# A change to a kernel

A Trainium2 kernel in raw Bass. Each change is traced through the code before it is run; then its result is given, and at the end why.

## The inputs

From the reference program:

~~~python
D_MODEL = 1024
BATCH = 1
SEQ = 1024
DEPTH = 1
CHUNK = 64
MIX_WIDTH = D_MODEL
POOL_WIDTH = MIX_WIDTH // 2
POOL_WINDOWS = (2, 4, 8, 16)
POOL_GROUPS = len(POOL_WINDOWS)
POOL_GROUP_DIM = POOL_WIDTH // POOL_GROUPS
HGRN_WIDTH = MIX_WIDTH - POOL_WIDTH
HGRN_EXPAND = 128
HGRN_HEADS = HGRN_WIDTH // HGRN_EXPAND
HGRN_DK = HGRN_EXPAND
HGRN_DV = HGRN_WIDTH // HGRN_HEADS
IN_COLS = POOL_WIDTH + 4 * HGRN_WIDTH
D_FF = 2816
CONV_WIDTH = 3
LN_EPS = 1e-5
RMS_EPS = 1e-6
ALPHA = (2.0 * DEPTH) ** 0.25
BETA = (8.0 * DEPTH) ** -0.25
_first_inputs = first_inputs
_narrow_inputs = first_inputs
MIX_WIDTH_2 = D_MODEL
ATTN_WIDTH = MIX_WIDTH_2 // 2
CONV_WIDTH_2 = MIX_WIDTH_2 - ATTN_WIDTH
HEAD_DIM = 64
N_ATTN_HEADS = ATTN_WIDTH // HEAD_DIM
N_CONV_GROUPS = CONV_WIDTH_2 // HEAD_DIM
CONV_KERNEL = 31
D_FF_2 = 4 * D_MODEL
Q_BLOCK = 128
EPS = 1e-6
IN_COLS_2 = 3 * ATTN_WIDTH + 2 * CONV_WIDTH_2 + N_ATTN_HEADS
_first_inputs_2 = second_inputs
CTX_LEN = 256
G_A = 4
def setup_inputs(seed=0):
    out = dict(first_inputs(seed))
    for name, value in second_inputs(seed + 1).items():
        if name != "x":
            out[name + "_2"] = value
    for name, value in third_inputs(seed + 2).items():
        if name != "x":
            out[name + "_3"] = value
    return out
def setup_inputs(seed=0):
    import zlib
    import numpy as np
    out = dict(_drawn_inputs(seed))
    spreads = {}
    factors = {}
    for name, (base, spread) in spreads.items():
        noise = np.random.default_rng([zlib.crc32(name.encode()), seed]).standard_normal(out[name].shape)
        drawn = base * np.exp(spread * noise) if base else spread * noise
        out[name] = __import__('jax').numpy.asarray(drawn.astype(out[name].dtype))
    for name, factor in factors.items():
        out[name] = (out[name] * factor).astype(out[name].dtype)
    return out
~~~

## The kernel

This version passes the check below. Parts that the changes do not touch are left out, as marked.

~~~python
from contextlib import ExitStack, contextmanager
import numpy as np
import concourse.bass as bass
from concourse import mybir
from concourse.alu_op_type import AluOpType as ALU
ACT = mybir.ActivationFunctionType
F32 = mybir.dt.float32
F32R = mybir.dt.float32r
AX_X = mybir.AxisListType.X
ds = bass.ds
P = 128
D = 1024
T = 1024
KT = D // P
HALF = 512
# ... lines 16 to 21 left out
CTX = 256
# ... lines 23 to 40 left out
class Core:
    def __init__(self, nc, ctx, inputs, out):
        self.nc, self.inp, self.out = nc, inputs, out
        def sb(name, shape, dt=F32):
            return ctx.enter_context(nc.sbuf_tensor(name, shape, dt))
# ... lines 46 to 49 left out
        self.X = over("residual", 0, [P, KT, T])
        self.H = over("gemm_input", 8, [P, KT, T])
        self.M = over("mixer", 16, [P, 20, T])
        self.T = over("scratch", 36, [P, 4, T])
        self.W = over("weight_slots", 40, [P, 4, SLAB])
        self.XR = over("residual_r", 0, [P, KT, T], F32R)
        self.HR = over("gemm_input_r", 8, [P, KT, T], F32R)
# ... lines 57 to 59 left out
        self.PW = over("pairs", 36, [P, 12, T])
        self.PWR = over("pairs_r", 36, [P, 12, T], F32R)
# ... lines 62 to 72 left out
        self.ones_d = sb("ones_d", [P, P])
# ... lines 74 to 80 left out
        self.gate_bias = sb("gate_bias", [P, 8])
        self.gate_tmp = sb("v_rstd", [P, 8])
        self.row_par = sb("row_params", [P, 4])
        self.logit_rows, self.max_in = self.rows[64:68, 0:T], self.rows[96:100, 0:T]
# ... lines 85 to 94 stand in the diff
        return self.par[:, at + j:at + j + n]
    def mask(self, level):
        return self.masks[:, level:level + 1, :].to_broadcast([P, NC_, P])
    @contextmanager
    def stage(self, *names):
        nc = self.nc
        self.stages += 1
        sems = [nc.alloc_semaphore(name=f"{n}_{self.stages}") for n in names]
# ... lines 103 to 120 left out
    def load_pair(self, sp, slot, dst, name, i):
        src = self.inp[name][i * P:(i + 1) * P, :].rearrange("p (a n) -> p a n", n=T)
        sp.dma_start(dst, src).then_inc(self.landed[slot], 16)
# ... lines 124 to 151 left out
def block1_mix(c, prefetch):
    M, H, PS, S = c.M, c.H, c.PS, c.small
    V = M[:, 16:20, :].rearrange("p a (b n) -> p (a b) n", n=HALF)
    halves = [slice(n * HALF, (n + 1) * HALF) for n in range(2)]
# ... lines 156 to 158 left out
    Wl, E = [c.T[:, 0, :], c.T[:, 1, :]], [c.T[:, 2, :], c.T[:, 3, :]]
# ... lines 160 to 187 left out
    before = {what: rounds[i - 2] if i >= 2 else None for i, what in enumerate(rounds)}
# ... lines 189 to 194 left out
    with c.stage("products", "drained", "hi_ready", "lo_ready", "w_hi", "w_lo", "pieces", "masks_set", "bounds", "exps", "chain",
# ... lines 196 to 243 left out
        def _(pe):
            def bank_free(what):
                if free_at[what]:
                    pe.wait_ge(drained, free_at[what])
            def unit(p, n, ks=range(KT), x_waits=False):
                if ks[0] == 0:
                    pe.wait_ge(w_lo, p + 1)
                    bank_free((p, n))
                for k in ks:
                    w = [c.WR[:, 2 * (p % 2) + x, k * P:(k + 1) * P] for x in range(2)]
                    out = PS[:, bank[p, n], :]
                    if x_waits:
                        pe.wait_ge(lo_ready, n * KT + k + 1)
                    pe.matmul(out, w[0], c.HR[:, k, halves[n]], start=k == 0, stop=False)
                    pe.matmul(out, w[0], c.XR[:, k, halves[n]], start=False, stop=False)
                    mm = pe.matmul(out, w[1], c.HR[:, k, halves[n]], start=False, stop=k == KT - 1)
                if ks[-1] == KT - 1:
                    mm.then_inc(products, 1)
# ... lines 262 to 284 left out
            def pair_free(what):
                prev = before[what]
# ... lines 287 to 377 left out
        def _(act):
            def drain(p, n, how):
                act.wait_ge(products, at[p, n])
                act.activation(target[p][:, halves[n]], PS[:, bank[p, n], :], how).then_inc(drained, 1)
# ... lines 382 to 385 left out
            def drain_pooled(count):
                for _ in range(count):
# ... lines 388 to 390 left out
                    act.activation(H[:, g, halves[n]], PS[:, bank[what], :], ACT.Identity,
                                   scale=c.vec("pool_scale", g)).then_inc(drained, 1)
# ... lines 393 to 512 left out
        def _(dve):
# ... lines 514 to 546 left out
            def sums(h):
                dve.wait_ge(logf, h + 1)
                dve.wait_ge(keys_ready, h + 1)
                dve.tensor_tensor_scan(bb(h), reset, lagged[h % 2], 0.0, ALU.mult, ALU.add).then_inc(summed, 1)
# ... lines 551 to 645 left out
            for h in range(4):
# ... lines 647 to 684 left out
                else:
                    dve.wait_ge(products, at[fill[-1]])
                    for g in range(3):
                        gate(g)
                if h == 3:
                    low_mix(range(0, 4))
                    dve.wait_ge(weight_hi, 1)
                    dve.tensor_tensor(c.PWR[:, 4, :], c.PW[:, 4, :], c.PWR[:, 5, :].bitcast(F32), ALU.subtract).then_inc(weight_lo, 1)
                    low_mix(range(4, 7))
                normalize(h)
            gate(3)
    for slot in range(2):
# ... lines 697 to 703 stand in the diff
        self.s = {name: s.get(name + f"_{n}") for name in NORM_SEMS}
# ... lines 705 to 711 stand in the diff
        self.acc0, self.mean0 = sum(4 if b.whole else 7 for b in of), len(of)
        self.split0 = 8 * sum(b.kind != "x" for b in before)
        self.half = slice(n * HALF, (n + 1) * HALF)
        self.acc = self.rstd = c.norm_half(n)
        mean, total = banks or (n, 2 + n)
        self.mean_bank, self.sum_bank = c.PS[:, mean, :], c.PS[:, total, :]
    def wait(self, eng, name, value):
        if name not in self.carried:
            eng.wait_ge(self.s[name], value)
    def x(self, k):
        return self.c.X[:, k, self.half]
    def work(self, k):
        return (self.c.X if self.kind in ("x", "both") else self.c.H)[:, k, self.half]
    def hi(self, k):
        return (self.c.XR if self.kind == "next" else self.c.MR)[:, k, self.half]
    def sq(self, k):
        if self.squares_in is not None:
            return self.squares_in[:, k // 2, (k % 2) * HALF:(k % 2 + 1) * HALF]
        return self.c.norm_half(2 + k)
# ... lines 731 to 737 stand in the diff
            dve.wait_ge(before.s["sums_done"], before.q + 1)
        dve.tensor_tensor(self.sq(2 * j), self.x(2 * j), self.x(2 * j + 1), ALU.add).then_inc(self.s["acc"], 1)
    def whole_mean(self, pe):
        for j in range(4):
            pe.wait_ge(self.s["acc"], self.acc0 + j + 1)
            mm = pe.matmul(self.mean_bank, self.c.ones_d[:, :], self.sq(2 * j), start=j == 0, stop=j == 3)
        mm.then_inc(self.s["mean_done"], 1)
    def sums(self, pe):
        for j in range(4):
            if j >= self.paired:
                pe.wait_ge(self.s["paired"], 4 * self.q + j + 1 - self.paired)
            mm = pe.matmul(self.sum_bank, self.c.ones_d[:, :], self.sq(2 * j), start=j == 0, stop=j == 3)
        mm.then_inc(self.s["sums_done"], 1)
    def add(self, eng, k, ready=None):
        if self.centred and k:
            if ready is not None:
                eng.wait_ge(*ready)
            if k >= 2:
                eng.wait_ge(self.s["acc"], self.acc0 + k - 1)
            eng.tensor_tensor(self.acc, self.x(0) if k == 1 else self.acc, self.x(k), ALU.add).then_inc(self.s["acc"], 1)
    def centre(self, dve, ks=range(KT)):
        if self.centred:
            if ks[0] == 0:
                self.wait(dve, "mean_done", self.mean0 + 1)
            for k in ks:
                dve.tensor_tensor(self.work(k), self.x(k), self.mean_bank, ALU.subtract).then_inc(self.s["centred"], 1)
    def pairs(self, eng, js=range(4)):
        for j in js:
            self.wait(eng, "squared", 8 * self.q + 2 * j + 2)
            eng.tensor_tensor(self.sq(2 * j), self.sq(2 * j), self.sq(2 * j + 1), ALU.add).then_inc(self.s["paired"], 1)
    def scale(self, dve, k):
        if k == 0:
            self.wait(dve, "rstd_ready", self.q + 1)
        if self.centred and not self.lean:
            dve.tensor_tensor(self.work(k), self.work(k), self.rstd, ALU.mult).then_inc(self.s["scaled"], 1)
        else:
            dve.scalar_tensor_tensor(out=self.work(k), in0=self.work(k) if self.centred else self.x(k), scalar=self.g(k),
                                     in1=self.rstd, op0=ALU.mult, op1=ALU.mult).then_inc(self.s["scaled"], 1)
    def low(self, dve, k):
        if self.centred and not self.lean:
            dve.wait_ge(self.s["applied"], self.applied0 + k + 1)
        else:
            dve.wait_ge(self.s["scaled"], 8 * self.q + k + 1)
        dve.wait_ge(self.s["hi_ready"], self.split0 + k + 1)
        if self.lean:
            dve.scalar_tensor_tensor(out=self.c.HR[:, k, self.half], in0=self.work(k), scalar=self.b(k),
                                     in1=self.hi(k).bitcast(F32), op0=ALU.add, op1=ALU.subtract).then_inc(self.s["lo_ready"], 1)
            return
        dve.tensor_tensor(self.c.HR[:, k, self.half], self.work(k), self.hi(k).bitcast(F32),
                          ALU.subtract).then_inc(self.s["lo_ready"], 1)
    def scale_low(self, dve, lag, between=None):
        for k in range(KT + lag):
            if k < KT:
                self.scale(dve, k)
# ... lines 792 to 795 left out
    def squares(self, act, ks=range(KT)):
        if self.prev is not None and ks[0] == 0:
            act.wait_ge(self.prev.s["sums_done"], self.prev.q + 1)
        for k in ks:
            if self.centred:
                act.wait_ge(self.s["centred"], self.full0 + k + 1)
# ... lines 802 to 807 stand in the diff
        act.activation(self.rstd, self.sum_bank, ACT.Ln, bias=self.eps).then_inc(self.s["logs"], 1)
        act.wait_ge(self.s["logs"], self.q + 1)
        act.activation(self.rstd, self.rstd, ACT.Exp, scale=-0.5).then_inc(self.s["rstd_ready"], 1)
    def apply(self, act, ks=range(KT)):
        for k in ks:
            hi = self.hi(k)
            if self.spilled is not None and k % 4 == 0:
                act.wait_ge(self.spilled[k // 4], 16)
            if self.centred or self.kind != "x":
                act.wait_ge(self.s["scaled"], 8 * self.q + k + 1)
            if not self.centred:
                if self.kind != "x":
                    act.activation(hi, self.work(k), ACT.Copy).then_inc(self.s["hi_ready"], 1)
                continue
            if self.lean:
                act.activation(hi, self.work(k), ACT.Identity, bias=self.b(k)).then_inc(self.s["hi_ready"], 1)
                continue
            if self.kind != "x":
                act.activation(hi, self.work(k), ACT.Identity, scale=self.g(k), bias=self.b(k)).then_inc(self.s["hi_ready"], 1)
                act.wait_ge(self.s["hi_ready"], self.split0 + k + 1)
            act.activation(self.work(k), self.work(k), ACT.Identity, scale=self.g(k),
                           bias=self.b(k)).then_inc(self.s["applied"], 1)
SIDE_SEMS = ("cond_ready", "ctx_in", "ctx_out", "ctx_mean", "ctx_centred", "ctx_sq", "ctx_sums", "ctx_log", "ctx_rstd",
             "ctx_scaled", "ada_a", "ada_b", "gemv", "summed", "ada_kept", "ada_step")
class ContextSide:
    FIRST, GROUPS, BOTH = 3, 12, 4
    def __init__(self, c):
        flat = lambda a: a.rearrange("p a b -> p (a b)")
        ctx = lambda a: flat(a).rearrange("p (k n) -> p k n", n=CTX)
        self.c = c
        self.x, self.sq = ctx(c.norm_tiles[0]), ctx(c.norm_tiles[1][:, 0:2, :])
        self.rstd = c.norm_tiles[1][:, 2, 0:CTX]
        self.part = [a.rearrange("p a (b n) -> p (a b) n", n=HALF) for a in (c.norm_tiles[0], c.norm_tiles[1][:, 0:2, :])]
        self.acc = [c.norm_tiles[1][:, 2, 0:HALF], c.norm_tiles[1][:, 2, HALF:]]
# ... lines 842 to 884 left out
NORM_SEMS = ("acc", "mean_done", "centred", "squared", "paired", "sums_done", "logs", "rstd_ready", "scaled", "hi_ready",
# ... lines 886 to 891 left out
def chain_stage(c, w_out, up, down, N, first, last, mix_scale=None, mix_gate=None, conv=False, bias=None, gate=None, alpha=None,
                x_affine=None, mix_src=None, prefetch=(), store=None, side=None, follow=None, lead=None):
    KD = 1 if conv else 2
    E = N - 1
    X, PS = c.X, c.PS
# ... lines 897 to 900 left out
    halves = [slice(n * HALF, (n + 1) * HALF) for n in range(2)]
    two = len(first) == 2
    mix_src = mix_src or (lambda k: c.H[:, k, :])
    units = [(0, 0), (1, 0), (0, 1), (1, 1)] + [(ch, n) for ch in range(2, E - 1) for n in range(2)]
# ... lines 905 to 907 left out
    half_at = counted(units)
    downs = [(ch, n) for ch in range(E - 1) for n in range(2)] + [(E, 0), (E, 1)]
    down_at = counted([(ch, n, m) for ch, n in downs for m in range(KT)])
# ... lines 911 to 940 left out
    unused = () if conv else ("tail_kept", "padded", "zeroed", "tap_done", "conv_done", "gelu_done", "prod_done")
    names = tuple(name for name in CHAIN_SEMS if name not in unused) + tuple(f"{name}_{n}" for name in NORM_SEMS for n in range(2))
    c.follow_at = seen[0]
    if side is not None:
        names += SIDE_SEMS
# ... lines 946 to 952 stand in the diff
            side.s = s
        if attention:
            lead.s = s
        (split_hi, split_ready, mix_hi, mix_lo, wo_done, wo_drained, x_scaled, up_done, up_drained, tail_kept, padded, zeroed,
         tap_done, conv_done, gelu_done, prod_done, hid_hi, hid_sq, hid_ready, down_done, down_drained) = [s.get(name) for name in CHAIN_SEMS]
        A, prev = [[], []], None
        for n in range(2):
            for spec in first:
                prev = HalfNorm(c, s, n, spec, A[n], prev, lambda k, n=n: (wo_drained, 8 * n + k + 1))
                A[n].append(prev)
        B, F = [], None
        for n in range(2):
            spread = dict(banks=(0, 0), squares_in=c.M[:, 12:16, :]) if follow is not None and n and not conv else {}
            prev = HalfNorm(c, s, n, last, A[n], prev, lambda k, n=n: (down_drained, down_at[E, n, k]), **spread)
            B.append(prev)
            if follow is not None and n == 0:
                F = HalfNorm(c, s, 0, follow, A[0] + [prev], prev,
                             lambda k, b=prev: (b.s["applied"], b.applied0 + k + 1))
        @block.sync
        def _(sp):
            def load_down(ch):
                if conv:
                    sp.dma_start(tiles_of("down", ch)[0], c.inp[down][ch * P:(ch + 1) * P, :]).then_inc(c.landed[2 + ch % 2], 16)
# ... lines 976 to 990 left out
            for ch in range(2, N):
# ... lines 992 to 996 left out
                if side is not None and ch == 4:
                    sp.wait_ge(s["ctx_scaled"], 1)
                    side.load(sp, 0, 0)
                    sp.dma_start(c.ctx_norm.rearrange("p (k n) -> p k n", n=CTX), side.sq).then_inc(s["ctx_out"], 16)
# ... lines 1001 to 1007 left out
                if conv:
                    sp.wait_ge(down_done, down_at[ch - 2, 1, 7])
                    load_down(ch)
                else:
# ... lines 1012 to 1014 left out
                    sp.wait_ge(down_done, down_at[ch - 2, 1, 7])
                    load_down(ch - 1)
            if side is not None:
                sp.wait_ge(up_done, up_at[E, 1, 1])
                sp.dma_start(c.PW[:, 8:10, :], c.ctx_norm.rearrange("p (a n) -> p a n", n=T)).then_inc(c.ctx_landed, 16)
                sp.wait_ge(c.ctx_landed, 16)
            if follow is not None and conv:
                sp.wait_ge(up_done, up_at[E - 1, 1, 1])
                c.load_pair(sp, 0, c.PW[:, 4:8:2, :], "w_in_2", 0)
                sp.wait_ge(up_done, up_at[E, 1, 1])
                c.load_pair(sp, 1, c.PW[:, 8:12:2, :], "w_in_2", 1)
                c.load_pair(sp, 2, c.M[:, 12:16:2, :], "w_in_2", 2)
# ... lines 1027 to 1034 stand in the diff
                sp.dma_start(c.spill[:, :, halves[0]], X[:, :, halves[0]]).then_inc(s["spilled"], 16)
                sp.wait_ge(s["spilled"], 16)
            if prefetch:
                sp.wait_ge(down_done, 8 * len(downs))
                prefetch_after(c, sp, None, 0, prefetch)
            if store is not None:
                for n in range(2):
                    for e in range(2):
                        sp.wait_ge(B[n].s["applied"], B[n].applied0 + 4 * e + 4)
                        sp.dma_start(c.out[:, 4 * e:4 * e + 4, halves[n]],
                                     X[:, 4 * e:4 * e + 4, halves[n]]).then_inc(store[2 * n + e], 16)
# ... lines 1046 to 1048 left out
        def _(pe):
            def mix_waits(n):
                return {k: (mix_lo, left_at[n, k]) for k in range(KT) if (n, k) in left_at}
            def unit(out, w_lo, w_hi, n, ready=None, middle=None):
                for k in range(KT):
                    if middle is not None and k == KT // 2:
                        middle(pe)
                    at = slice(k * P, (k + 1) * P)
                    if ready is not None and k in ready:
                        pe.wait_ge(*ready[k])
                    pe.matmul(out, w_hi[:, at], c.MR[:, k, halves[n]], start=k == 0, stop=False)
                    pe.matmul(out, w_hi[:, at], c.HR[:, k, halves[n]], start=False, stop=False)
                    mm = pe.matmul(out, w_lo[:, at], c.MR[:, k, halves[n]], start=False, stop=k == KT - 1)
                return mm
            def mix_unit(n, m, middle=None):
# ... lines 1064 to 1068 left out
                _, w_lo, w_hi = mix_tiles(m)
                unit(PS[:, 4 + idx % 4, :], w_lo, w_hi, n, mix_waits(n) if m == 0 else None, middle).then_inc(wo_done, 1)
            def up_unit(ch, n, m, middle=None):
# ... lines 1072 to 1078 left out
                _, w_lo, w_hi = tiles_of("up", ch)
                norm = A[n][-1]
                unit(PS[:, 2 * m + n, :], w_lo[:, m, :], w_hi[:, m, :], n,
                     {k: (norm.s["lo_ready"], norm.split0 + 1 + k) for k in range(KT)} if ch == 0 and m == 0 else None, middle).then_inc(up_done, 1)
            def down_half(ch, n, ms=range(KT)):
                pe.wait_ge(split_ready, split_at["down", ch])
                pe.wait_ge(hid_ready, hid_at[ch, n, KD - 1])
                _, w_lo, w_hi = tiles_of("down", ch)
# ... lines 1087 to 1098 left out
            def down_last(n, ms):
                for ch in (E - 1, E):
                    pe.wait_ge(split_ready, split_at["down", ch])
                    pe.wait_ge(hid_ready, hid_at[ch, n, KD - 1])
                    _, w_lo, w_hi = tiles_of("down", ch)
# ... lines 1104 to 1218 left out
        def _(act):
# ... lines 1220 to 1227 left out
            def round_slab(kind, ch):
                slot = ch % 2 if kind == "up" else down_slot[ch]
                act.wait_ge(c.landed[slot], landed_at[kind, ch])
                src, _, hi = tiles_of(kind, ch)
                act.activation(hi, src, ACT.Copy).then_inc(split_hi, 1)
# ... lines 1233 to 1262 left out
            def affine(n):
                norm = A[n][1]
                for k in range(KT):
                    act.wait_ge(norm.s["centred"], norm.full0 + k + 1)
                    act.activation(X[:, k, halves[n]], X[:, k, halves[n]], ACT.Identity, scale=x_affine[0],
                                   bias=x_affine[1](k)).then_inc(x_scaled, 1)
# ... lines 1269 to 1353 left out
            for ch in range(2, E - 1 if conv else E):
# ... lines 1355 to 1367 left out
                else:
# ... lines 1369 to 1378 left out
                    if side is not None and ch == 2:
                        act.preload_act_table_set("natural_log_exp_and_others")
                        act.wait_ge(s["ctx_centred"], 1)
                        act.activation(side.sq, side.x, ACT.Square).then_inc(s["ctx_sq"], 1)
                        act.wait_ge(s["ctx_sums"], 1)
                        act.activation(side.rstd, PS[:, 1, 0:CTX], ACT.Ln, bias=c.ln_eps[:, :]).then_inc(s["ctx_log"], 1)
                        act.wait_ge(s["ctx_log"], 1)
                        act.activation(side.rstd, side.rstd, ACT.Exp, scale=-0.5).then_inc(s["ctx_rstd"], 1)
                    if side is not None and side.group(ch) is not None:
                        side.keep(act, side.group(ch))
            if conv:
# ... lines 1390 to 1401 left out
                round_slab("down", E)
# ... lines 1403 to 1405 left out
                B[0].squares(act)
                gelu(E - 1, 1)
                round_hidden(E - 1, 1)
# ... lines 1409 to 1414 stand in the diff
                for k in range(KT):
                    B[0].apply(act, range(k, k + 1))
                    F.squares(act, range(k, k + 1))
                return
            round_slab("down", E - 1)
            evacuate(E, 0, 0)
            evacuate(E, 0, 1)
            round_slab("down", E)
            if follow is not None:
                B[0].squares(act)
# ... lines 1425 to 1428 left out
            if follow is not None:
# ... lines 1430 to 1432 left out
                B[1].squares(act, range(2, 7))
                F.root(act)
                B[1].squares(act, range(7, 8))
            else:
                for n in range(2):
                    B[n].squares(act)
                    B[n].root(act)
                    B[n].apply(act)
        if follow is not None and conv:
            @block.gpsimd
            def _(pool):
# ... lines 1444 to 1452 stand in the diff
                B[0].pairs(pool)
                for k in range(1, KT):
                    F.add(pool, k, (B[0].s["scaled"], 8 * B[0].q + 8))
                B[1].pairs(pool, range(0, 1))
                F.pairs(pool)
                B[1].pairs(pool, range(1, 3))
        @block.vector
        def _(dve):
            def split_mix_pair(m):
                dve.wait_ge(split_hi, split_at["mix", m])
                src, lo, hi = mix_tiles(m)
                dve.tensor_tensor(lo, src, hi.bitcast(F32), ALU.subtract).then_inc(split_ready, 1)
# ... lines 1465 to 1469 left out
            def split_slab(kind, ch):
                dve.wait_ge(split_hi, split_at[kind, ch])
                src, lo, hi = tiles_of(kind, ch)
                dve.tensor_tensor(lo, src, hi.bitcast(F32), ALU.subtract).then_inc(split_ready, 1)
# ... lines 1474 to 1510 left out
            def drain(ch, n, m, norm=None):
                x, ps = X[:, m, halves[n]], PS[:, 4 + m % 4, :]
                at = down_at[ch, n, m]
                dve.wait_ge(down_done, at)
                if ch >= 1:
                    dve.wait_ge(down_drained, down_at[ch - 1 if ch < E else E - 2, n, m])
                elif x_affine is not None:
                    dve.wait_ge(x_scaled, 8 * n + m + 1)
                if ch == 0 and alpha is not None:
                    dve.scalar_tensor_tensor(out=x, in0=x, scalar=alpha, in1=ps, op0=ALU.mult,
                                             op1=ALU.add).then_inc(down_drained, 1)
                elif gate is not None:
                    dve.scalar_tensor_tensor(out=x, in0=ps, scalar=gate(m), in1=x, op0=ALU.mult,
                                             op1=ALU.add).then_inc(down_drained, 1)
                else:
                    dve.tensor_tensor(x, x, ps, ALU.add).then_inc(down_drained, 1)
                if norm is not None and norm.centred and m:
                    dve.wait_ge(down_drained, at)
                    norm.add(dve, m)
            def drains(ch, n, ms=range(KT), norm=None):
                for m in ms:
                    drain(ch, n, m, norm)
# ... lines 1533 to 1721 left out
            b0, b1 = B
            if conv:
                conv_tile(E - 1, 0, 0)
                drains(E - 2, 0, range(0, 4))
# ... lines 1726 to 1728 left out
                drains(E - 2, 0, range(4, 8))
                low_hidden(E - 1, 0, 0)
                drains(E - 2, 1, range(0, 4))
                split_slab("down", E - 1)
                drains(E - 2, 1, range(4, 8))
# ... lines 1734 to 1739 left out
                drains(E, 0)
                b0.centre(dve)
                conv_tile(E - 1, 1, 1)
                product(E - 1, 1)
                low_hidden(E - 1, 1, 0)
                conv_tile(E, 1, 0)
# ... lines 1746 to 1757 stand in the diff
            split_slab("down", E)
            drains(E, 0, range(KT), b0)
            if follow is not None:
                low_hidden(E, 1, 0)
                for k in range(KT):
                    b0.scale(dve, k)
                low_hidden(E, 1, 1)
                for m in range(4):
                    drain(E, 1, m)
                    F.centre(dve, range(2 * m, 2 * m + 2))
                drains(E, 1, range(4, 5))
                c.follow_split(dve, s["slab_hi"], s["slab_lo"])
                drains(E, 1, range(5, 8))
# ... lines 1771 to 1775 left out
            drains(E, 1, range(0, 4), b1)
            for k in range(KT):
                b0.scale(dve, k)
            drains(E, 1, range(4, 8), b1)
# ... lines 1780 to 1784 left out
def block2_project(c, final, norm):
    M, H, PS, TAPS = c.M, c.H, c.PS, 31
# ... lines 1787 to 1791 left out
    halves = [slice(n * HALF, (n + 1) * HALF) for n in range(2)]
    units = [(i, m, n) for n in range(2) for i in range(3) for m in range(2)]
    units += [(i, m, n) for i in range(3, 9) for m in range(1 if i == GATE else 2) for n in range(2)]
    unit_at = counted(units)
    v_at = {(i, t): 34 + 8 * (i - 9) + t + 1 for i in (9, 10) for t in range(NC_)}
# ... lines 1797 to 1803 stand in the diff
                 "spilled_1", "set_up", "q_landed", "k_landed", "logits_landed", "operands", *names) as (
# ... lines 1805 to 1812 stand in the diff
            if i == 2:
                return M[:, 12:16:2, :], c.MR[:, 0:4:2, :], c.MR[:, 1:4:2, :]
            at, n = 4 + 4 * slot[i], 1 if i == GATE else 2
            return (c.PW[:, at:at + 2 * n:2, :], c.PWR[:, at:at + 2 * n:2, :], c.PWR[:, at + 1:at + 2 * n:2, :])
        @block.sync
        def _(sp):
            for e, done in enumerate((spilled_0, spilled_1)):
                sp.wait_ge(B1.s["applied"], 4 * e + 4)
                sp.dma_start(c.spill[:, 4 * e:4 * e + 4, halves[1]], c.X[:, 4 * e:4 * e + 4, halves[1]]).then_inc(done, 16)
            for i in range(3, SLABS):
                sp.wait_ge(products, last_of[i - 3 if i < 5 else i - 2])
                if i == GATE:
                    sp.dma_start(tiles(i)[0], c.inp["w_in_2"][i * P:(i + 1) * P, 0:T].unsqueeze(1)).then_inc(c.landed[slot[i]], 16)
                elif i < 9:
                    c.load_pair(sp, slot[i], tiles(i)[0], "w_in_2", i)
                else:
                    c.load_pair(sp, slot[i], tiles(i)[0], "w_v_2", i - 9)
# ... lines 1830 to 1835 left out
            for x, landed in enumerate((q_landed, k_landed)):
                sp.wait_ge(drained, unit_at[5 + 2 * x, 0, 1])
                for y in (0, 64):
                    sp.dma_start(M[y:y + 64, 4 + x, :], M[0:64, 8 + 4 * x, :]).then_inc(landed, 16)
# ... lines 1840 to 1846 stand in the diff
            def then(ins):
                nonlocal done
                done += 1
                ins.then_inc(set_up, 1)
                pool.wait_ge(set_up, done)
            pool.wait_ge(F1.s["sums_done"], 1)
            then(pool.memset(c.logit_rows, 1.0))
            then(pool.memset(c.max_in, 1.0))
            for e in range(2):
                then(pool.memset(c.values[e][:, :, 64 - 64 * e:128 - 64 * e], 1.0))
                own, other = slice(64 * e, 64 * e + 64), slice(64 - 64 * e, 128 - 64 * e)
# ... lines 1858 to 1862 left out
            then(pool.tensor_copy(c.PWR[64:68, 2, :], c.max_in))
# ... lines 1864 to 1866 left out
            then(pool.tensor_copy(c.PWR[64:68, 3, :], c.logit_rows))
            pool.wait_ge(q_landed, 32)
            pool.tensor_copy(c.PWR[0:64, 2, :], M[0:64, 4, :]).then_inc(operands, 1)
        @block.tensor
        def _(pe):
# ... lines 1872 to 1878 stand in the diff
                bank_free(at)
# ... lines 1880 to 1903 stand in the diff
                _, w_lo, w_hi = tiles(i)
                for t in range(NC_):
                    at = v_at[i, t]
                    bank_free(at)
                    out, ts = PS[:, (at - 1) % 8, 0:256], slice(t * P, (t + 1) * P)
                    for k in range(KT):
                        a, ks = k // 4, slice(k % 4 * 256, (k % 4 + 1) * 256)
                        pe.matmul(out, c.XR[:, k, ts], w_hi[:, a, ks], start=k == 0, stop=False)
                        pe.matmul(out, c.XR[:, k, ts], w_lo[:, a, ks], start=False, stop=False)
                        mm = pe.matmul(out, c.HR[:, k, ts], w_hi[:, a, ks], start=False, stop=k == KT - 1)
                    mm.then_inc(products, 1)
        @block.scalar
        def _(act):
            def round_slab(i):
                act.wait_ge(c.landed[slot[i]], base[slot[i]] + 16 * in_slot[i])
                src, _, hi = tiles(i)
                act.activation(hi, src, ACT.Copy).then_inc(split_hi, 1)
            def evacuate(i, m, n, out, func=ACT.Copy):
                at = unit_at[i, m, n]
                act.wait_ge(products, at)
                act.activation(out, PS[:, (at - 1) % 8, :], func).then_inc(drained, 1)
            def gate_pair(i, m, n):
                if m == 0:
# ... lines 1927 to 1942 stand in the diff
                gate_pair(*u)
            round_slab(3)
            for u in units[8:12]:
                gate_pair(*u)
            evacuate(3, 0, 0, M[:, 3, halves[0]])
            round_slab(4)
# ... lines 1949 to 1951 left out
            for n in range(2):
                at = unit_at[GATE, 0, n]
                act.wait_ge(products, at)
                act.activation(z[:, halves[n]], PS[0:8, (at - 1) % 8, :], ACT.Identity,
                               bias=c.row_par[0:8, 0:1]).then_inc(drained, 1)
                if n == 0:
                    round_slab(GATE + 1)
            act.wait_ge(drained, unit_at[GATE, 0, 1])
            act.activation(l, z, ACT.Abs).then_inc(row_step, 1)
            act.wait_ge(row_step, 1)
            act.activation(l, l, ACT.Exp, scale=-1.0).then_inc(row_step, 1)
            act.wait_ge(row_step, 2)
            act.activation(l, l, ACT.Ln, bias=1.0).then_inc(row_step, 1)
            for i in range(5, 9):
                for m in range(2):
                    for n in range(2):
                        evacuate(i, m, n, M[:, 8 + 2 * (i - 5) + m, halves[n]])
                        if m == 0 and n == 0:
                            round_slab(i + 1)
            for i in (9, 10):
                for t in range(NC_):
                    at = v_at[i, t]
                    act.wait_ge(products, at)
                    act.activation(V[:, t, (i - 9) * 256:(i - 8) * 256], PS[:, (at - 1) % 8, 0:256], ACT.Copy).then_inc(drained, 1)
                    if i == 9 and t == 2:
                        round_slab(10)
# ... lines 1978 to 1984 stand in the diff
                dve.wait_ge(drained, unit_at[k, 1, 1])
                if k:
                    dve.wait_ge(taps, k * TAPS)
# ... lines 1988 to 1996 left out
                        dve.wait_ge(taps, k * TAPS + j)
                        dve.scalar_tensor_tensor(out=out, in0=U[:, j:j + T], scalar=w, in1=out, op0=ALU.mult,
                                                 op1=ALU.add).then_inc(taps, 1)
# ... lines 2000 to 2009 stand in the diff
            F1.scale_low(dve, 2)
            gated(0)
            conv(0, 0, 8)
# ... lines 2013 to 2045 left out
def block2_mix(c, prefetch):
    M, H, PS, S = c.M, c.H, c.PS, c.small
    halves = [slice(n * HALF, (n + 1) * HALF) for n in range(2)]
# ... lines 2049 to 2058 left out
    sq = [[half_tile(c.PW[:, 11, :], n) for n in range(2)], [half_tile(spare[:, 2, :], 1)] * 2]
# ... lines 2060 to 2113 left out
    with c.stage("ones_set", "raw_landed_0", "raw_landed_1", "logits_landed", "from_act", "from_dve",
# ... lines 2115 to 2402 left out
        def _(act):
# ... lines 2404 to 2414 left out
            def maxima(h, g):
# ... lines 2416 to 2419 left out
                act.activation(max_rows[u % 2][:, 0, :], rows_bank(("turn", h, g))[0:4, 0:P], ACT.Copy,
                               scale=-1.0).then_inc(max_hi, 1)
# ... lines 2422 to 2444 left out
            def bias(i):
# ... lines 2446 to 2466 left out
            def gate(k):
                act.wait_ge(ln_scaled, 4 + k + 1)
                act.activation(M[:, k, :], M[:, k, :], ACT.Silu, scale=c.vec("conv_ln_g_2", k),
                               bias=c.vec("conv_ln_b_2", k)).then_inc(gated, 1)
# ... lines 2471 to 2637 left out
        self.sq = [c.PW[:, 11, self.half], c.norm_tiles[1][:, 2, self.half]]
# ... lines 2639 to 2651 left out
        act.activation(self.rstd, self.rstd, ACT.Exp, scale=-0.5).then_inc(self.s["tail_act"], 1)
# ... lines 2653 to 2671 left out
def block3_mixer(c, prefetch, final, norm):
    M, H, PS, S, rows = c.M, c.H, c.PS, c.small, c.rows
    base = list(c.loads)
    halves = [slice(n * HALF, (n + 1) * HALF) for n in range(2)]
# ... lines 2676 to 2711 left out
    gain, bias = c.T[:, 3, 0:HALF], c.T[:, 3, HALF:]
# ... lines 2713 to 2724 left out
    def tiles(name):
        if name in ("q", "vals0", "v0"):
            return M[:, 0:4:2, :], c.hidR[:, 0:4:2, :], c.hidR[:, 1:4:2, :]
        if name == "o0":
            return c.norm_tiles[0][:, 0:1, :], c.o_slotR[:, 0:1, :], c.o_slotR[:, 1:2, :]
        if name == "o1":
            return M[:, 2:3, :], c.hidR[:, 2:3, :], c.hidR[:, 3:4, :]
        at, n = {"gate": (10, 1), "o2": (4, 1), "o3": (6, 1), "u1": (8, 2)}.get(name, (4, 2))
        return c.PW[:, at:at + 2 * n:2, :], c.PWR[:, at:at + 2 * n:2, :], c.PWR[:, at + 1:at + 2 * n:2, :]
# ... lines 2734 to 2743 left out
    units = [("gate", 0, 0)] + [(w, m, 0) for w in "qk" for m in range(2)]
# ... lines 2745 to 2759 left out
    with c.stage(*norm_names, "spilled", "sel_landed", "rows_out", "gb_landed_0", "gb_landed_1", "wq_landed_0", "wq_landed_1", "tables_landed",
# ... lines 2761 to 2773 left out
        ns, spilled = dict(zip(norm_names, sems)), sems[len(norm_names)]
        B1 = HalfNorm(c, {f"{name}_1": ns.get(f"{name}_final") for name in NORM_SEMS}, 1, final, [], None, None, banks=(0, 0),
                      squares_in=M[:, 12:16, :], carried=("squared",), paired=3)
        F0 = HalfNorm(c, ns, 0, norm, [], None, None, carried=("rstd_ready",))
        F1 = HalfNorm(c, ns, 1, norm, [], None, None, banks=(4, 6), spilled=(spilled, spilled))
# ... lines 2779 to 2873 left out
        def _(pe):
            def bank_free(u):
                if freed_by[u]:
                    pe.wait_ge(drained, freed_by[u])
            def lo_ready(w):
# ... lines 2879 to 2882 left out
            def unit(w, m, n, ready=None):
                u = (w, m, n)
                lo_ready(w)
                bank_free(u)
                out = PS[:, bank_of[u], :]
                _, lo, hi = tiles(w)
                for k in range(KT):
                    ks = slice(k * P, (k + 1) * P)
                    if ready is not None:
                        pe.wait_ge(ready, k + 1)
                    pe.matmul(out, hi[:, m, ks], c.XR[:, k, halves[n]], start=k == 0, stop=False)
                    pe.matmul(out, hi[:, m, ks], c.HR[:, k, halves[n]], start=False, stop=False)
                    mm = pe.matmul(out, lo[:, m, ks], c.XR[:, k, halves[n]], start=False, stop=k == KT - 1)
                mm.then_inc(products, 1)
# ... lines 2897 to 3093 left out
        def _(act):
            def round_slab(w):
                slot, n = in_slot[w]
                act.wait_ge(c.landed[slot], base[slot] + 16 * n)
                src, _, hi = tiles(w)
                act.activation(hi, src, ACT.Copy).then_inc(split_hi, 1)
# ... lines 3100 to 3120 left out
            def gates(n):
                act.wait_ge(products, done_at["gate", 0, n])
                act.activation(rows[:, halves[n]], PS[:, bank_of["gate", 0, n], :], ACT.Identity,
                               bias=c.row_par[:, 1:2]).then_inc(drained, 1)
# ... lines 3125 to 3132 left out
            for k in range(KT):
                scale, shift = [c.ada[:, 2 * (i + k) + 1:2 * (i + k) + 2] for i in (8, 0)]
# ... lines 3135 to 3147 left out
            act.activation(rows[:, T:TT], PS[:, bank_of["gate_ctx", 0], 0:CTX], ACT.Identity,
                           bias=c.row_par[:, 1:2]).then_inc(drained, 1)
# ... lines 3150 to 3463 left out
def build(nc, inputs, out, blocks=(1, 2, 3), upto=99):
    with ExitStack() as ctx:
        c = Core(nc, ctx, inputs, out)
        c.rms_eps = ctx.enter_context(nc.sbuf_tensor("rms_eps", [P, 1], F32))
        c.ln_eps = ctx.enter_context(nc.sbuf_tensor("ln_eps", [P, 1], F32))
# ... lines 3469 to 3484 left out
        X, H, XR, HR = [tile_of(b) for b in (c.X, c.H, c.XR, c.HR)]
        g = lambda name: lambda k: c.vec(name, k)
        ones_d, ln_eps, rms_eps = c.ones_d[:, :], c.ln_eps[:, :], c.rms_eps[:, :]
# ... lines 3488 to 3595 left out
~~~

## The check

Each version is built for the chip and then run in the instruction-level simulator with its race detector on. The run must end, and the outputs must be finite and agree with the reference within bounds. A version can fail by a data race, a semaphore race, a deadlock, NaN or inf, wrong values, a read of memory that it has not written, or a refusal by the build. The simulator fills memory that was never written with NaN and refuses most reads of bytes that still belong to an earlier tile.

## Change 1, to the kernel above

~~~diff
--- before.py
+++ after.py
@@ -85,10 +85,12 @@
         self.values = [self.norm_tiles[1][:, e, :].rearrange("p (t n) -> p t n", n=P) for e in range(2)]
         self.mean_of = [self.masks[:, 4 + e, :] for e in range(2)]
         self.upper = self.small[:, 40:41]
+        self.rest_of_sum = self.M[:, 9, HALF:T]
         self.ones_h = sb("ones_half", [P, P])
         self.PS = ctx.enter_context(nc.psum_tensor("psum", [P, 8, 512], F32))
         self.landed = [ctx.enter_context(nc.semaphore(f"slab_landed_{i}")) for i in range(4)]
         self.loads = [0] * 4
+        self.first_spilled = [ctx.enter_context(nc.semaphore(f"first_spilled_{i}")) for i in range(2)]
         self.retired, self.stages = [], 0
     def vec(self, name, j=0, n=1):
         at = param_columns()[0][name][0]
@@ -697,7 +699,7 @@
         c.loads[slot] += 80
 class HalfNorm:
     def __init__(self, c, s, n, spec, before, prev, x_ready, banks=None, squares_in=None, carried=(), paired=0,
-                 spilled=None):
+                 spilled=None, rest=None):
         self.c, self.n, self.prev, self.x_ready = c, n, prev, x_ready
         self.kind, self.centred = spec["kind"], spec.get("centre", True)
         self.g, self.b, self.eps = spec["g"], spec.get("b"), spec["eps"]
@@ -705,7 +707,7 @@
         self.carried, self.spilled, self.squares_in = carried, spilled, squares_in
         self.whole = bool(before) and before[-1].kind == "x" and spec["kind"] == "split"
         self.q = len(before)
-        self.paired = paired
+        self.paired, self.rest = paired, rest
         self.lean = self.centred and self.kind in ("split", "next")
         of = [b for b in before if b.centred]
         self.full0, self.applied0 = 8 * len(of), 8 * sum(not b.lean for b in of)
@@ -731,7 +733,10 @@
     def mean(self, pe):
         if self.centred:
             self.wait(pe, "acc", self.acc0 + 7)
-            pe.matmul(self.mean_bank, self.c.ones_d[:, :], self.acc, start=True, stop=True).then_inc(self.s["mean_done"], 1)
+            mm = pe.matmul(self.mean_bank, self.c.ones_d[:, :], self.acc, start=True, stop=self.rest is None)
+            if self.rest is not None:
+                mm = pe.matmul(self.mean_bank, self.c.ones_d[:, :], self.rest, start=False, stop=True)
+            mm.then_inc(self.s["mean_done"], 1)
     def add_pair(self, dve, j, before):
         dve.wait_ge(before.s["applied"], before.applied0 + 2 * j + 2)
         if j == 0:
@@ -802,6 +807,11 @@
             else:
                 act.wait_ge(*self.x_ready(k))
             act.activation(self.sq(k), self.work(k) if self.centred else self.x(k), ACT.Square).then_inc(self.s["squared"], 1)
+    def squares_of(self, act, norm):
+        act.wait_ge(self.prev.s["sums_done"], self.prev.q + 1)
+        for k in range(KT):
+            act.wait_ge(norm.s["scaled"], 8 * norm.q + k + 1)
+            act.activation(self.sq(k), norm.work(k), ACT.Square, scale=norm.g(k), bias=norm.b(k)).then_inc(self.s["squared"], 1)
     def root(self, act):
         act.preload_act_table_set("natural_log_exp_and_others")
         self.wait(act, "sums_done", self.q + 1)
@@ -946,7 +956,7 @@
     if attention:
         names += TAIL_SEMS
     if follow is not None:
-        names += ("spilled",) if conv else ("spilled", "slab_hi", "slab_lo")
+        names += ("slab_hi", "rest") if conv else ("spilled", "slab_hi", "slab_lo")
     with c.stage(*names) as (block, *sems):
         s = dict(zip(names, sems))
         if side is not None:
@@ -1027,8 +1037,7 @@
                 for e in range(2):
                     sp.wait_ge(B[0].s["applied"], B[0].applied0 + 4 * e + 4)
                     sp.dma_start(c.spill[:, 4 * e:4 * e + 4, halves[0]],
-                                 X[:, 4 * e:4 * e + 4, halves[0]]).then_inc(s["spilled"], 16)
-                sp.wait_ge(s["spilled"], 32)
+                                 X[:, 4 * e:4 * e + 4, halves[0]]).then_inc(c.first_spilled[e], 16)
             elif follow is not None:
                 c.follow_slabs(sp)
                 sp.wait_ge(B[0].s["scaled"], 8 * B[0].q + 8)
@@ -1409,6 +1418,8 @@
                 pad_half(E)
                 evacuate(E, 1, 0)
                 evacuate(E, 1, 1)
+                act.wait_ge(c.landed[0], c.follow_at + 16)
+                act.activation(c.PWR[:, 4:8:2, :], c.PW[:, 4:8:2, :], ACT.Copy).then_inc(s["slab_hi"], 1)
                 gelu(E, 1)
                 round_hidden(E, 1)
                 B[0].root(act)
@@ -1444,9 +1455,9 @@
                 for k in range(1, KT):
                     B[0].add(pool, k, (down_drained, down_at[E, 0, k]))
                 B[0].pairs(pool)
-                for k in range(1, KT):
+                for k in range(1, 5):
                     B[1].add(pool, k, (down_drained, down_at[E, 1, k]))
-                F.pairs(pool, range(0, 3))
+                F.pairs(pool, range(0, 2))
         if follow is not None and not conv:
             @block.gpsimd
             def _(pool):
@@ -1746,12 +1757,22 @@
                 conv_tile(E, 1, 1)
                 product(E, 1)
                 low_hidden(E, 1, 0)
-                for k in range(0, 4):
+                drains(E, 1, range(0, 2))
+                b0.scale(dve, 0)
+                drain(E, 1, 2)
+                b0.scale(dve, 1)
+                drain(E, 1, 3)
+                for k in range(2, 8):
                     b0.scale(dve, k)
-                for m in range(4):
-                    drain(E, 1, m)
-                    b0.scale(dve, 4 + m)
-                drains(E, 1, range(4, 8))
+                drains(E, 1, range(4, 7))
+                dve.wait_ge(prod_done, half_at[E, 1])
+                dve.wait_ge(down_drained, down_at[E, 1, 6])
+                dve.tensor_tensor(c.rest_of_sum, X[:, 5, halves[1]], X[:, 6, halves[1]], ALU.add).then_inc(s["rest"], 1)
+                drain(E, 1, 7)
+                dve.wait_ge(down_drained, down_at[E, 1, 7])
+                dve.wait_ge(s["rest"], 1)
+                dve.tensor_tensor(c.rest_of_sum, c.rest_of_sum, X[:, 7, halves[1]], ALU.add).then_inc(s["rest"], 1)
+                F.pairs(dve, range(2, 4))
                 return
             low_hidden(E, 0, 0)
             low_hidden(E, 0, 1)
@@ -1797,7 +1818,7 @@
     last_of = [unit_at[i, 0 if i == GATE else 1, 1] for i in range(9)] + [v_at[9, 7], v_at[10, 7]]
     slot = [0, 1, 2] + [(i + 1) % 2 for i in range(3, SLABS)]
     in_slot = [slot[:i + 1].count(slot[i]) for i in range(SLABS)]
-    names = ["paired_0", "sums_done_0", "logs_0", "rstd_ready_0", "scaled_0", "hi_ready_0", "lo_ready_0"]
+    names = ["sums_done_0", "logs_0", "rstd_ready_0", "scaled_0", "hi_ready_0", "lo_ready_0"]
     names += ["mean_done_1", "centred_1", "squared_1", "paired_1", "sums_done_1", "logs_1", "rstd_ready_1", "scaled_1", "applied_1"]
     names += [f"next_{n}" for n in ("squared", "paired", "sums_done", "logs", "rstd_ready", "scaled", "hi_ready", "lo_ready")]
     with c.stage("products", "drained", "split_hi", "split_ready", "u_ready", "taps", "row_step", "padded", "spilled_0",
@@ -1805,8 +1826,8 @@
             block, products, drained, split_hi, split_ready, u_ready, taps, row_step, padded, spilled_0, spilled_1, set_up, q_landed,
             k_landed, logits_landed, operands, *sems):
         ns = dict(zip(names, sems))
-        F0 = HalfNorm(c, ns, 0, norm, [], None, None, banks=(6, 7), carried=("squared",), paired=3)
-        B1 = HalfNorm(c, ns, 1, final, [], F0, None, banks=(6, 7), carried=("acc",))
+        F0 = HalfNorm(c, ns, 0, norm, [], None, None, banks=(6, 7), carried=("squared",), paired=4, spilled=c.first_spilled)
+        B1 = HalfNorm(c, ns, 1, final, [], F0, None, banks=(6, 7), carried=("acc",), rest=c.rest_of_sum)
         F1 = HalfNorm(c, {f"{name}_1": ns.get(f"next_{name}") for name in NORM_SEMS}, 1, norm, [], B1,
                       lambda k: (B1.s["applied"], k + 1), banks=(6, 6), spilled=(spilled_0, spilled_1))
         def tiles(i):
@@ -1840,7 +1861,6 @@
                 sp.wait_ge(landed, 32)
         @block.gpsimd
         def _(pool):
-            F0.pairs(pool, range(3, 4))
             B1.pairs(pool)
             F1.pairs(pool)
             done = 0
@@ -1872,7 +1892,22 @@
             def bank_free(at):
                 if at > 8:
                     pe.wait_ge(drained, at - 8)
-            def unit(i, m, n, ready=None):
+            def first_units(n, ready):
+                pe.wait_ge(split_ready, 1)
+                _, w_lo, w_hi = tiles(0)
+                for m in range(2):
+                    bank_free(unit_at[0, m, n])
+                for k in range(KT):
+                    ks = slice(k * P, (k + 1) * P)
+                    pe.wait_ge(ready, k + 1)
+                    for m in range(2):
+                        out = PS[:, (unit_at[0, m, n] - 1) % 8, :]
+                        pe.matmul(out, w_hi[:, m, ks], c.XR[:, k, halves[n]], start=k == 0, stop=False)
+                        pe.matmul(out, w_hi[:, m, ks], c.HR[:, k, halves[n]], start=False, stop=False)
+                        mm = pe.matmul(out, w_lo[:, m, ks], c.XR[:, k, halves[n]], start=False, stop=k == KT - 1)
+                        if k == KT - 1:
+                            mm.then_inc(products, 1)
+            def unit(i, m, n, middle=None):
                 pe.wait_ge(split_ready, i + 1)
                 _, w_lo, w_hi = tiles(i)
                 at = unit_at[i, m, n]
@@ -1880,24 +1915,21 @@
                 out = PS[:, (at - 1) % 8, :]
                 for k in range(KT):
                     ks = slice(k * P, (k + 1) * P)
-                    if ready is not None:
-                        pe.wait_ge(ready, k + 1)
+                    if middle is not None and k == KT // 2:
+                        middle(pe)
                     pe.matmul(out, w_hi[:, m, ks], c.XR[:, k, halves[n]], start=k == 0, stop=False)
                     pe.matmul(out, w_hi[:, m, ks], c.HR[:, k, halves[n]], start=False, stop=False)
                     mm = pe.matmul(out, w_lo[:, m, ks], c.XR[:, k, halves[n]], start=False, stop=k == KT - 1)
                 mm.then_inc(products, 1)
             B1.mean(pe)
             F0.sums(pe)
-            unit(0, 0, 0, F0.s["lo_ready"])
-            unit(0, 1, 0)
-            unit(1, 0, 0)
-            B1.sums(pe)
+            first_units(0, F0.s["lo_ready"])
+            unit(1, 0, 0, B1.sums)
             unit(1, 1, 0)
-            unit(2, 0, 0)
+            unit(2, 0, 0, F1.sums)
             unit(2, 1, 0)
-            F1.sums(pe)
-            unit(0, 0, 1, F1.s["lo_ready"])
-            for u in units[7:]:
+            first_units(1, F1.s["lo_ready"])
+            for u in units[8:]:
                 unit(*u)
             for i in (9, 10):
                 pe.wait_ge(split_ready, i + 1)
@@ -1927,16 +1959,15 @@
                     evacuate(i, 0, n, M[:, i, halves[n]])
                 else:
                     evacuate(i, 1, n, M[:, 4 + i, halves[n]], ACT.Sigmoid)
-            round_slab(0)
+            round_slab(1)
             F0.root(act)
-            F0.apply(act)
-            round_slab(1)
-            B1.squares(act)
+            for k in range(KT):
+                F0.apply(act, range(k, k + 1))
+                B1.squares(act, range(k, k + 1))
             round_slab(2)
             B1.root(act)
-            for k in range(KT):
-                B1.apply(act, range(k, k + 1))
-                F1.squares(act, range(k, k + 1))
+            F1.squares_of(act, B1)
+            B1.apply(act)
             F1.root(act)
             F1.apply(act)
             for u in units[:8]:
@@ -1978,7 +2009,8 @@
         @block.vector
         def _(dve):
             def split_slab(i):
-                dve.wait_ge(split_hi, i + 1)
+                if i:
+                    dve.wait_ge(split_hi, i)
                 src, lo, hi = tiles(i)
                 dve.tensor_tensor(lo, src, hi.bitcast(F32), ALU.subtract).then_inc(split_ready, 1)
             def gated(k):
@@ -2000,10 +2032,9 @@
             dve.memset(U[:, 0:TAPS - 1], 0.0).then_inc(padded, 1)
             dve.wait_ge(padded, 1)
             split_slab(0)
-            B1.centre(dve, range(0, 4))
+            B1.centre(dve)
             F0.scale_low(dve, 2)
             split_slab(1)
-            B1.centre(dve, range(4, 8))
             split_slab(2)
             for k in range(KT):
                 B1.scale(dve, k)
~~~

### Trace

1. The diff, hunk by hunk.
   - Core: new view `rest_of_sum = M[:, 9, HALF:T]`; two kernel-long semaphores `first_spilled`.
   - HalfNorm: new `rest`; `mean` can use two matmuls; new `squares_of`.
   - chain stage names: conv loses "spilled", gains "slab_hi" and "rest".
   - chain SP: spills of X half 0 increment `first_spilled[e]`, and the wait for 32 goes.
   - chain ACT: a Copy from `c.PW[:, 4:8:2, :]` to `c.PWR[:, 4:8:2, :]`.
   - chain Pool: `B[1].add` for k 1..4, `F.pairs` for 0..1.
   - chain DVE: new order of drains and scales, sums into `rest_of_sum`, `F.pairs` 2..3.
   - block2_project: no "paired_0", F0 `paired=4` with `spilled`, B1 `rest`; Pool loses one pair.
   - block2_project PE: `first_units`, `middle` hooks.
   - block2_project ACT: no `round_slab(0)`, interleaved apply/squares, `F1.squares_of` before `B1.apply`.
   - block2_project DVE: `split_slab(i)` waits `split_hi >= i`; B1 is centred in one go.

2. The mean. Pool adds k=1..4 into acc, so acc holds x0+..+x4. DVE writes `X5 + X6` to rest, waits `s["rest"], 1`, then adds X7. All eight chunks are covered once. The X reads follow waits on `down_drained` for 6 and then 7. `start=True, stop=False` followed by `start=False, stop=True` on one bank is one accumulation group. B1 carries "acc", so no in-stage count is needed. M tile 9 is taken after `prod_done` for half_at[E, 1]; its other users are in left-out lines. In block2_project the printed evacuation to M 8 and up starts with slab 5, long after the mean.

3. The spill. Can F0.apply overwrite X half 0 before it is stored? `apply` waits `self.spilled[k // 4], 16` at k=0 and k=4. XR half 0 is written only after that. F0.scale writes H and only reads X. Each semaphore has one DMA and waits for its full 16, as the Trainium skill's DMA page requires. Closed.

4. Pairs. `F.pairs(pool, range(0, 2))` plus `F.pairs(dve, range(2, 4))` gives j=0..3. F0 with paired=4 waits for none in `sums`, so "paired_0" is unused. For j=2, DVE waits squared 8q+6, which ACT reaches after B0.apply(5). That needs B0's scales, all issued earlier on DVE. No cycle.

5. Slab 0, layout. The next stage's `tiles(0)` has slot 0, so at = 4 and n = 2. It returns src = PW[:, 4:8:2] (tiles 4, 6), lo = PWR[:, 4:8:2] (4, 6) and hi = PWR[:, 5:8:2] (5, 7). The removed `round_slab(0)` did `src, _, hi = tiles(i)` and copied src to hi, that is to tiles 5 and 7. The replacement is `act.activation(c.PWR[:, 4:8:2, :], c.PW[:, 4:8:2, :], ACT.Copy)`. Both names start at 36, so this rounds the source in place. Does anything else write tiles 5 and 7? `load_pair(sp, 0, c.PW[:, 4:8:2, :], "w_in_2", 0)` fills only 4 and 6. In block2_project `round_slab` now starts at 1, slot 1, tiles 9 and 11. No printed line supplies slab 0's high part.
   Block 1's `c.PWR[:, 4, :], c.PW[:, 4, :], c.PWR[:, 5, :].bitcast(F32)` shows the same layout, high in the odd tile.

6. Consequence. `split_slab(0)` computes lo = round(w) - S, where S is what tiles 5 and 7 hold. These lie in `weight_slots`, which the chain stage used for its weights, so S is most likely old finite weight data (`tiles_of` is left out). `first_units` sums w_hi·XR + w_hi·HR + w_lo·XR = S·(XR+HR) + (round(w)-S)·XR. The S·XR terms cancel, except that lo is now the size of a weight and is itself rounded to float32r. What remains is about w·XR, plus S·HR where w·HR belongs, plus rounding of lo and of w. The original low part of w is lost in place. The output is not garbage: it has roughly the accuracy of one reduced-precision pass, in slab 0's two column blocks for both halves of T. The kernel pays three matmuls per product to avoid exactly this error, which suggests that the bound is tighter. The bound is not printed.

7. Is the Copy ordered? It waits `c.landed[0], c.follow_at + 16`; the load was issued after `up_done` for E-1. It needs nothing from later ACT work, so no hang shows. DVE reads in the next stage, and `if i:` drops the wait only for slab 0. For slab 1 the wait is `split_hi >= 1`, the first increment in this stage. Counts agree. The computation of `follow_at` is left out.

8. PSUM in block2_project. Units at=1..6 use banks 0..5; at=7 and 8 use 6 and 7. B1.mean is in bank 6, F0.sums and B1.sums in 7, F1.sums in 6. B1.sums needs B1's pairs, whose last squares are queued after F0.root has read bank 7. F1.sums needs F1's squares, which wait for B1's sums and scales, hence after centring read bank 6. `first_units(1, ...)` waits F1 `lo_ready`, after both roots. `first_units` interleaves two groups in two different banks, so no `first_mm` clears the other's bits. Closed.

9. `squares_of`. It squares g·work+b from the scaled X, the value `B1.apply` later stores; the X write follows on the same ACT queue. F1.scale on DVE then reads X. It waits `rstd_ready`, whose Ln and Exp come after B1.apply on ACT, but no longer waits on `applied` through the squares. The order rests on ACT's queue: the Trainium skill's PSUM page calls ScalarE's queue strict FIFO. It does not say outright that a later instruction's increment proves an earlier one's write. This is a possible race report, not a certain one.

10. Remaining order. ACT alternates F0.apply(k) and B1.squares(k). The latter needs `centred` k+1, and DVE finishes all eight centres before F0.scale. B1.squares overwrites the shared squares only after F0's `sums_done`. No cycle. In the chain's DVE code, scales 0, 1 and 2..7 each occur once, and drains 0..7 each occur once.

11. Weighing. The fault certain on every schedule is step 5: slab 0's high part is never written to tiles 5 and 7, and the source is rounded in place. Its effect is finite and partly cancels, so it would surface as an error above the bound, not NaN. Second is the thinner ordering of step 9, which would be reported as a data race. The forecast is wrong values, with some room for the error fitting inside the bound.

Verdict before the run: it gives wrong values (chance of passing: 14 in 100).

### Result

The version read memory that it had not written, or went out of bounds.

~~~text
RuntimeError: Attempt to read data for sbuf tensor pairs_59 (id: 17) accessed memory that's potentially conflicting with
  - pairs_r_60 (line 49, 
~~~

## Trying a fix

Step 5 found it. The message, cut after `pairs_r_60 (line 49,`, refuses a read through `pairs_59`, the `c.PW` view. Likely it is the read of slab 0 by `split_slab(0)`, whose tiles the Copy overwrote through `c.PWR`. The high part belongs in tiles 5 and 7.

~~~diff
--- before.py
+++ after.py
@@ -1420,5 +1420,5 @@
                 evacuate(E, 1, 1)
                 act.wait_ge(c.landed[0], c.follow_at + 16)
-                act.activation(c.PWR[:, 4:8:2, :], c.PW[:, 4:8:2, :], ACT.Copy).then_inc(s["slab_hi"], 1)
+                act.activation(c.PWR[:, 5:8:2, :], c.PW[:, 4:8:2, :], ACT.Copy).then_inc(s["slab_hi"], 1)
                 gelu(E, 1)
                 round_hidden(E, 1)
~~~

The source in tiles 4 and 6 stays intact, and `split_slab(0)` and `first_units` find the high part where `tiles(0)` names it. The new write to tiles 5 and 7 needs them free; the load waits for `up_done` of E - 1, whose slab likely spans tiles 4 to 7. Remaining risks are users of M tile 9 in left-out lines and the ordering of step 9, which the refused read could have hidden. Both weigh less than the fault removed. Chance of passing: 85 in 100.

The patched version passed the check.

The pass confirms that the Copy's destination was the fault; the patched version was not run on a chip. The patch cures it: the source keeps its bytes and `hi` gets its writer, in the same stage and order, so it gives up nothing of the change. That tiles 5 and 7 are free then, and that `split_slab(0)` made the refused read, rest partly on left-out lines. The check reported nothing else in the patched version.

## Why change 1 failed

The rule comes from the check: most reads are refused when their bytes belong to another tensor's name. A slab's source must therefore not be overwritten through another name before the low part is taken from it; the low part needs the unrounded values in any case. Before the change, `round_slab(0)` in block2_project took source and destination from the same `tiles(0)`, so the rounding went beside the source.

A chip has no tensor names and would not stop. By the code it would be harmed: the low part of slab 0's weights is lost, and old bytes in tiles 5 and 7 serve as its high part. The size of the output error was not measured.

The trace in hindsight. Step 5 found the faulty line and noted that it "rounds the source in place", but did not ask under which name those bytes are read next. Step 6 then took `split_slab(0)` as finite arithmetic, "lo = round(w) - S", and assumed that both of its reads would be allowed. Step 11 named the right fault, but its forecast of wrong values skipped the refusal that precedes any comparison.

The algebra of step 6 holds up to rounding: w·XR + S·HR.

Step 9's ordering is the same in the patched version, which leaves `squares_of` and `B1.apply` alone. The detector reported nothing there, which settles nothing about the chip.

To carry over. When a change moves a producer of one of several overlapping views into another stage, compare its destination slice with the slice that the consumer's `tiles` returns, and follow every read of those bytes by view name before working out values.
